# A change to a kernel

A Trainium2 kernel in raw Bass. Each change is traced through the code before it is run; then its result is given, and at the end why.

## The inputs

From the reference program:

~~~python
D_MODEL = 1024
BATCH = 1
SEQ = 512
DEPTH = 1
N_META = 16
BLOCK = 128
LEAD = BLOCK
FOX_HD = 64
FOX_HEADS = D_MODEL // FOX_HD
FOX_W = FOX_HEADS * FOX_HD
RET_HEADS = 4
RET_DK = D_MODEL // (2 * RET_HEADS)
RET_DV = 2 * RET_DK
RET_QK = RET_HEADS * RET_DK
RET_V = RET_HEADS * RET_DV
D_FF = ((8 * D_MODEL // 3 + 127) // 128) * 128
IN_SIZES = (FOX_W, FOX_W, FOX_W, FOX_HEADS, RET_QK, RET_QK, RET_V, RET_V, D_MODEL, D_MODEL)
N_IN = sum(IN_SIZES)
IN_SPLITS = [int(s) for s in np.cumsum(IN_SIZES)[:-1]]
EPS = 1e-6
GN_EPS = 1e-5
ROPE_BASE = 10000.0
FORGET_BIAS_INIT = 3.0
NEG = -1e30
_first_inputs = first_inputs
_narrow_inputs = first_inputs
DEPTH_2 = 2
GRID_W = 64
CTX_LEN = 256
HEAD_DIM = 64
NA_HEADS = 6
NA_WIN_R = 8
NA_WIN_C = 16
SG_GROUPS = 4
SG_CHUNK = 128
GQA_Q_HEADS = 6
GQA_KV_HEADS = 2
Q_BLOCK = 128
ROPE_THETA = 10000.0
D_A = NA_HEADS * HEAD_DIM
D_B = SG_GROUPS * HEAD_DIM
D_C = GQA_Q_HEADS * HEAD_DIM
D_MIX = D_A + D_B + D_C
N_MOD = 6
def setup_inputs(seed=0):
    out = dict(first_inputs(seed))
    for name, value in second_inputs(seed + 1).items():
        if name != "x":
            out[name + "_2"] = value
    return out
def setup_inputs(seed=0):
    import zlib
    import numpy as np
    out = dict(_drawn_inputs(seed))
    spreads = {}
    factors = {'b_mod_2': 4.01,
     'rpb_2': 34.637,
     'b_s_2': 35.327,
     'g_sgu_2': 39.426,
     'g_q_2': 8.0,
     'g_k_2': 8.0,
     'g_out_2': 8.0}
    for name, (base, spread) in spreads.items():
        noise = np.random.default_rng([zlib.crc32(name.encode()), seed]).standard_normal(out[name].shape)
        drawn = base * np.exp(spread * noise) if base else spread * noise
        out[name] = jnp.asarray(drawn.astype(out[name].dtype))
    for name, factor in factors.items():
        out[name] = (out[name] * factor).astype(out[name].dtype)
    return out
~~~

## The kernel

This version passes the check below. Parts that the changes do not touch are left out, as marked.

~~~python
import concourse.bass as bass
from concourse import mybir
import numpy as np
F32 = mybir.dt.float32
F32R = mybir.dt.float32r
BF16 = mybir.dt.bfloat16
U16 = mybir.dt.uint16
ACT = mybir.ActivationFunctionType
ALU = mybir.AluOpType
AX = mybir.AxisListType.X
D = 1024
KT = 8
# ... lines 13 to 37 left out
        self.sem, self.step, self.n, self.at, self.known = sem, step, 0, {}, False
    def did(self, *keys):
        self.n += self.step
        for k in keys:
            self.at[k] = self.n
        return self.sem, self.step
    def here(self, key):
        self.at[key] = self.n
    def of(self, key):
        return self.sem, self.at[key] if self.known else 0
# ... lines 48 to 50 left out
    def then_inc(self, sem, step):
        return self
# ... lines 53 to 57 left out
    def activation(self, *a, **k):
        return Counted()
    def tensor_tensor(self, *a, **k):
        return Counted()
# ... lines 62 to 81 left out
    def wait_ge(self, *a, **k):
        return None
    def preload_act_table_set(self, *a):
        return None
class Shared:
    def __init__(self, nc, A, out):
        self.nc, self.A, self.out = nc, A, out
        self.order, self.bank_of, self.slot, self.before, self.opened, self.attends = [], {}, {}, {}, {}, {}
# ... lines 90 to 95 left out
        self.pool = Signal(nc.alloc_semaphore("pool_results"))
# ... lines 97 to 100 left out
        self.copied = [[Signal(nc.alloc_semaphore(f"copied_{x}{i}"), 16) for x in ("high", "low")] for i in range(2)]
# ... lines 102 to 109 left out
    def load(self, key):
        if key not in self.loads:
            self.loads[key] = Signal(self.nc.alloc_semaphore("load_" + "_".join(map(str, key))), 16)
        return self.loads[key]
    def at(self, name, shape, dt, offset):
        assert offset % 32 == 0, (name, offset)
        size = 2 if dt in (BF16, U16) else 4
        for s in shape[1:]:
            size *= s
        assert BASE + offset + size <= 229368, (name, offset + size)
        t = self.nc.alloc_sbuf_tensor_at("r_" + name, shape, dt, offset=BASE + offset)
        return t, (offset + size + 31) // 32 * 32
    def buffers(self):
        at = self.at
# ... lines 124 to 138 left out
        self.SQ1, _ = at("SQ1", [128, 8, T1], F32, P0)
        self.XC1, _ = at("XC1", [128, 8, T1], F32, p)
# ... lines 141 to 144 left out
        CR1, _ = at("CR1", [128, 2, 1024], F32, p)
# ... lines 146 to 176 left out
        self.LF, _ = at("LF", [16, 5, T1], F32, P1)
        self.YAs, self.YBs, self.MX = [None, None], [None, None], [None, None]
        self.M1, p = at("M1", [128, 8, TX], F32, P1)
        self.MX[0], _ = at("MXh", [128, 8, TX], F32R, p)
        self.YA, _ = at("YA", [128, 8, TX], F32, P1)
# ... lines 182 to 187 left out
        self.MX[1], _ = at("MXl", [128, 8, TX], F32R, p)
        p = self.weight_slots("mixed", 3, P2)
        self.PAm, _ = at("PAm", [128, 3, 264], F32, p)
        self.X2, self.O, self.H3 = [None, None], [None, None], [None, None]
        self.X2[0], P4 = at("X2h", [128, 8, 768], F32R, P0)
        self.SQ2, _ = at("SQ2", [128, 8, 768], F32, P0)
        self.OT, _ = at("OT", [128, 6, 1024], F32, P0)
# ... lines 195 to 199 left out
        self.XC2, _ = at("XC2", [128, 8, 768], F32, P5)
        assert CR2e <= P5
# ... lines 202 to 206 left out
        assert pm <= TOP
        CR3, p = at("CR3", [128, 1024], F32, p)
        self.JK, p = at("JK", [128, 1024], F32, p)
        assert p <= TOP
        self.CR = [(CR1[:, 0, :], CR1[:, 1, :]), (CR2[:, :], CR3[:, :])]
        self.weight_slots("top", 3, TOP)
        self.QC, p = at("QC", [128, 3, 768], F32, P4)
# ... lines 214 to 219 left out
        assert p <= P5
        self.ZV, p = at("ZV", [128, 6, 256], F32, P6)
        self.GS, p = at("GS", [128, 256], F32, p)
        self.WS, p = at("WS", [128, 4, 128], F32, p)
        self.BM, P7 = at("BM", [128, 768], F32, p)
# ... lines 225 to 236 stand in the diff
        assert p <= P6
    def weight_slots(self, name, n, p):
        h, p = self.at(f"W{name}h", [128, n, 1024], F32R, p)
        l, p = self.at(f"W{name}l", [128, n, 1024], F32R, p)
        for i in range(n):
            self.slots.append((name, h[:, i, :], l[:, i, :]))
# ... lines 243 to 266 left out
    def plans(self):
# ... lines 268 to 289 left out
        for l in range(2):
            nb = [c_, a_, b_] if l == 0 else [a_, b_]
            add(f"a{l}", [c_, a_, b_], lambda k, c, l=l: mod(l, 1, k, c), lambda k, c, l=l: mod(l, 0, k, c),
                self.X2, 16, self.XC2, self.SQ2, self.PA, self.norms["d0"].ended if l else into_0,
# ... lines 294 to 304 left out
        self.norms["d0"].pair(self.norms["a1"])
# ... lines 306 to 323 left out
    def qk_out(self, l, s, c):
        dst, nm, m, chs, g, mul = qk_item(l, s)
        c0, n = chs[c]
        t = {"QA": self.QA, "KA": self.KA, "QC": self.QC, "KC": self.KC}[dst]
        return t[:, m, c0 - 16:c0 - 16 + n]
    def qk_third(self, l, s, c):
        c0, n = self.norms[f"a{l}"].chunks[c]
        dst, nm, m, chs, g, mul = qk_item(l, s)
        t = {"QA": self.QA, "KA": self.KA, "QC": self.QC, "KC": self.KC}[dst]
# ... lines 333 to 341 left out
class Norm:
    def __init__(self, p, id, chunks, scale, bias, dst, off, XC, SQ, PA, ready, needs):
        self.id, self.chunks, self.scale, self.bias, self.dst, self.off = id, chunks, scale, bias, dst, off
        self.XC, self.SQ, self.PA, self.ready, self.needs, self.p = XC, SQ, PA, ready, needs, p
# ... lines 346 to 352 left out
        self.bmean, self.bvar = s[:, m, 16:17], s[:, m, 17:18]
# ... lines 354 to 384 left out
    def out(self, i, k):
        return [(self.p.pool if k >= 4 else self.p.dve, ("low", self.id, i, k // 4))]
# ... lines 387 to 420 left out
QK_ITEMS = [("QC", "qc", 0, "gq", 0.125), ("QA", "qa", 0, None, 0.125), ("KC", "kc", 0, "gk", 1.0),
            ("QA", "qa", 1, None, 0.125), ("QC", "qc", 1, "gq", 0.125), ("QA", "qa", 2, None, 0.125),
            ("KA", "ka", 0, None, 1.0), ("QC", "qc", 2, "gq", 0.125), ("KA", "ka", 1, None, 1.0),
# ... lines 424 to 443 left out
def stacked_fox(p, h):
    by = [p.act, p.dve] if h in FOX_OWN else p.copied[h % 2]
    return [(p.act, ("sk_high", h)), (p.pool, ("sq_low", h)), (p.pool, ("sk_low", h)), (by[0], ("sk_twice", h)),
# ... lines 447 to 465 left out
    return [(t, c) for s in range(14) for t, f, c in qk_steps(l, s) if f == "mean"]
def qk_slot(l, s, c):
    return qk_means(l).index((s, c)) % 2
def qk_before(l, s, c):
# ... lines 470 to 478 stand in the diff
    out = []
    for s in range(len(tiles) + lag * (chunks - 1)):
        out += [(tiles[s - lag * c], c) for c in range(chunks) if 0 <= s - lag * c < len(tiles)]
    return out
def ffn_items(f, lag, gate, others=()):
    tiles = []
    for ci, (j0, nj) in enumerate(CH):
        for j in range(j0, j0 + nj):
            tiles += [("fa", j, 8), ("fb", j, 8)]
# ... lines 488 to 490 left out
    for i, x in enumerate(items):
        out.append(x)
        while n < len(others) and n * (len(items) - 24) < (i - 12) * len(others):
            out.append((others[n], 0, None))
# ... lines 495 to 510 left out
class Group:
    def __init__(self, tiles, chunks, lead, gate):
        self.tiles, self.chunks, self.lead, self.gate = tiles, chunks, lead, gate
        self.at = {c: 0 for c in chunks}
    def due(self, ready):
        low = min(self.at.values())
        for c in sorted(self.chunks, key=lambda c: (self.at[c], c)):
            i = self.at[c]
            if i < len(self.tiles) and i - low < self.lead and ready(self.gate(c)):
# ... lines 520 to 525 left out
def woven(items, chains):
    t, pos, out = 0.0, 0, []
    at = [x[2] if x[1] is None else None for x in chains]
    todo = [list(x[0]) for x in chains]
    def ready(j):
        return j is None or (not todo[j] and at[j] is not None and at[j] <= t)
    while pos < len(items) or any(todo):
        due = [j for j in range(len(chains)) if todo[j] and at[j] is not None and at[j] <= t]
        if due:
            j = min(due, key=lambda j: at[j])
            s, took, later = todo[j].pop(0)
            out.append(s)
            if s[0] == "root" and s[1].then is None:
                out.append(("apply", *s[1:]))
# ... lines 540 to 543 left out
        if isinstance(x, Group):
# ... lines 545 to 547 left out
            x = x.due(ready)
        elif x is not None:
            if ready(x[2]):
# ... lines 551 to 553 left out
        if x is not None:
            out.append(x[0])
# ... lines 556 to 564 left out
def first_sequence(p):
# ... lines 566 to 570 left out
    items.append((("bar", "mix"), 0, 3))
    for s in range(4):
        items.append((("rk", s, 1), 2.8, 3))
        if s >= 2:
            items.append((("radd", s - 2), 0, None))
        if s >= 1:
            items.append((("rturn", s - 1), 0.9, None))
    items.append((("close", "values"), 0, None))
    begin = [(("square", n1, 0), 1.0, 0.9), (("square", n1, 1), 1.0, 0.0), (("ahead", 0), 0.0, 0.0),
             (("guess", n1, 0), 0.5, 0.0), (("newton", n1, 0), 0.0, 0.0), (("guess", n1, 1), 0.5, 0.0),
             (("apply", n1, 0), 0.0, 7.0), (("ahead", 2), 0.0, 0.0)]
    chains = [(begin, None, 8.0), ([(("newton", n1, 1), 0.0, 0.0), (("apply", n1, 1), 0.0, 7.5), (("ahead", AHEAD), 0.0, 0.0)], None, 19.5)]
# ... lines 583 to 620 left out
def latent_sequence(p, l):
# ... lines 622 to 642 left out
            tiles += [(("fa", f), j, 8), (("fb", f), j, 8)]
# ... lines 644 to 648 left out
    chains = [(chain([b], c), ("oo", l, 7, c), 2.0) for c in range(nc)]
    ends = [("fo", f, (2, 7), c) for c in range(nc)]
    if l == 0:
        items.append((("open", "latent", [(p.mm, ("fo", "g0", 2, 7, 2))]), 0, None))
# ... lines 653 to 668 left out
class Unit:
    def __init__(self, n, h, i, half, blocks, ready, out, add=(), bias=None, keys=()):
        self.n, self.h, self.i, self.half, self.blocks, self.ready, self.keys = n, h, i, half, blocks, ready, keys
        self.out, self.add, self.bias, self.hooks, self.head_done = out, add, bias, [], False
class FoxUnits:
    def __init__(self, p):
        self.p, self.id, self.l, self.units, self.joined, self.lag, self.slots = p, "fox", None, [], True, 2, 4
        late = fox_steps(False)
        for h in range(16):
            sel, v = p.SEL[:, h, :].bitcast(BF16), h // 2 * 128
            for i in range(4):
# ... lines 680 to 687 left out
                keys = [(0, max(256, min(n, 512)), 0)] + ([(512, n, 512)] if n > 512 else [])
                d = Unit(n, h, i, h % 2,
                         [16 + 128 * j for j in range(i + 1)],
                         stacked_fox(p, h) + [(p.dve, "cumulated")], None, add, None, keys)
                d.head_done = i == 3
                d.hooks = [("fox", *x[1:]) for x in late if x[0] == 4 * h + i]
                self.units.append(d)
# ... lines 695 to 700 left out
    def turned(self, d):
# ... lines 702 to 724 left out
class LatentUnits:
    def __init__(self, p, l):
# ... lines 727 to 730 left out
        for n, h in enumerate(HEADS):
            kh = h if h < 6 else 3 * (h // 3)
            ready = [(p.dve if h == 6 else p.pool, ("sq_low", l, h)), (p.act, ("sk_high", l, kh)),
                     (p.pool, ("sk_low", l, kh)), *second_keys(p, l, kh)]
            head = []
            for i in range(nz):
                if h < 6:
                    V, half, col = p.VA[:, :, h // 2 * 128:h // 2 * 128 + 128], h % 2, h * 64
                    context = [V[:, 3, :], V[:, 4, :]]
                else:
                    V, half, col = p.VC, (h - 6) // 3, 640 + (h - 6) * 64
                    context = [V[:, 4, :], V[:, 5, :]]
                out, bias = p.OT[:, i, col:col + 64], None
                if i >= 4:
                    m, keys, blocks = 256, [(0, 256, 512)], [(0, 128, context[0]), (128, 128, context[1])]
                elif h >= 6:
                    m, keys = 768, [(0, 512, 0), (512, 768, 512)]
                    blocks = [(128 * j, 128, V[:, j, :]) for j in range(6)]
                else:
                    m, keys = 512, [(0, 256, [0, 64, 192, 256][i]), (256, 512, 512)]
                    blocks = [[(64, 128, V[:, 0, :]), (0, 64, V[0:64, 5, :])],
                              [(0, 128, V[:, 0, :]), (128, 128, V[:, 1, :])],
                              [(0, 128, V[:, 1, :]), (128, 128, V[:, 2, :])],
                              [(64, 128, V[:, 2, :]), (192, 64, V[0:64, 6, :])]][i]
# ... lines 755 to 761 stand in the diff
            self.last[h] = len(self.units) - 1
            if h < 5:
                head[0].hooks.append(("bias_load", h + 1))
                head[3].hooks.append(("bias_add", h + 1))
            if n < 11:
                head[0].hooks.append(("keys", HEADS[n + 1]))
                head[1].hooks.append(("queries", HEADS[n + 1]))
            if 1 <= h <= 4:
                for i in range(4):
                    j = 4 * (h - 1) + i
                    if j < 2 * nz:
                        head[i].hooks.append(("squares", j // 2, 1 + j % 2))
            if h == 11:
                head[3].hooks.append(("bias_add", 0))
            if h == 5:
                head[0].hooks.append(("root", 6, 18))
                for i in (1, 2, 3):
                    for j in range(nz)[2 * i - 2:2 * i]:
                        head[i].hooks += [("scale", j, 1), ("scale", j, 2)]
        self.units[nz].hooks.append(("gate_guess",))
        self.units[nz + 1].hooks.append(("gate_root",))
        for i in range(nz):
            self.units[i].hooks.append(("gate_stats", i))
            self.units[nz + 1 + i].hooks.append(("gate_scale", i))
            self.units[nz + 3 + i].hooks.append(("gating", i))
            self.units[nz + 3 + i].hooks.append(("gated", i))
    def qk(self, d, a, z):
        p, s, ks, c = self.p, d.h % 2, key_slot(d.h), d.i * 128
        return p.QSA[:, s, c:c + 128], p.KSA[:, ks, a:z], p.KLA[:, ks, a:z]
    def exps(self, u, a, z):
        return self.p.PbA[:, u % 3, a:z]
class Engine:
    def __init__(self, p):
        self.p = p
    def begin(self, e):
        self.e, self.used, self.next, self.fin, self.tile, self.partial = e, 0, 0, set(), {}, []
        self.look = AHEAD
    def get(self, name, idx, cols, raw=False):
        i = self.used
        self.used += 1
        if len(self.p.order) == i:
            self.p.order.append((name, idx, cols, raw))
        assert self.p.order[i] == (name, idx, cols, raw)
# ... lines 805 to 810 left out
        order, before = self.p.order, self.p.before
# ... lines 812 to 822 left out
    def partial_sum(self, N, kind, i):
        n = len(self.partial)
        self.partial.append((kind, N.id, i))
# ... lines 826 to 833 left out
class TensorE(Engine):
    def begin(self, e):
        super().begin(e)
        self.mark, self.bank, self.free, self.divided = self.p.mm, 0, [[] for _ in range(8)], False
# ... lines 838 to 858 left out
    def fill(self, key, b=None):
# ... lines 860 to 864 left out
        for _ in range(n):
# ... lines 866 to 899 left out
    def lin(self, name, idx, kt, X, off, chunks, key, freed, ready=None, first=0):
# ... lines 901 to 915 left out
    def lin_tok(self, name, g, X, tiles, key, freed, ready=None):
# ... lines 917 to 935 left out
    def tile_item(self, name, idx, kt, X, off, at, key, freed, first, last, ready=None, start=0):
# ... lines 937 to 1010 left out
            self.features(p.OT, tiles, (f,), ("of", l, ci), lambda f: (p.dve, ("of", l, ci, f)),
                          lambda f: [(p.scaled_by(f)[0], ("scaled", l, tiles[-1], p.scaled_by(f)[1]))])
# ... lines 1013 to 1022 left out
            self.tile_item(f"w2_{nm}", (l, m), 8, p.X2, 16, N.chunks[c], ("qk3", l, s, c),
                           (p.act, ("qk3", l, s, c)), first, last, self.entered(N, c))
# ... lines 1025 to 1073 left out
        x, before = self.partial_sum(N, kind, i)
# ... lines 1075 to 1107 left out
        xc, before = self.partial_sum(N, "crosses", i)
        xs, before = self.partial_sum(N, "squares", i)
# ... lines 1110 to 1148 left out
    def features(self, src, tiles, cols, key, freed, ready=None):
# ... lines 1150 to 1232 left out
    def project(self, which, m, i, k0, k1):
# ... lines 1234 to 1236 left out
        if i == 0 and k0 == 0:
            self.half = self.get("w_f" + which, (m,), 1024)
            e.wait_ge(*p.lo.of(self.half))
# ... lines 1240 to 1268 left out
    def scores(self, A, u):
# ... lines 1270 to 1276 left out
        for a, z, k in d.keys:
            extra = [x for x in d.add if a <= x[2] < z]
            q, high, low = A.qk(d, k, k + z - a)
# ... lines 1280 to 1286 left out
    def turned(self, A, u):
# ... lines 1288 to 1407 left out
class ScalarE(Engine):
    def begin(self, e):
        super().begin(e)
        self.mark, self.logs, self.row = self.p.act, False, {}
    def split(self, i):
# ... lines 1413 to 1419 left out
        e.activation(p.w(i, cols)[0], p.Wf[:, i % NW, 0:cols], ACT.Copy).then_inc(*p.hi.did(i))
# ... lines 1421 to 1435 left out
    def step(self, what, *a):
# ... lines 1437 to 1502 left out
        elif what == "qk":
# ... lines 1504 to 1506 left out
            e.wait_ge(*p.mm.of(("qk3", l, s, c)))
            src = p.psb(p.bank(("qk3", l, s, c)), 256)
# ... lines 1509 to 1518 left out
    def evacuate(self, N, kind, key, i, scale=32.0):
        p, e = self.p, self.e
        x, before = self.partial_sum(N, kind, i)
# ... lines 1522 to 1524 left out
        e.activation(N.PA[:, x, 0:N.n(i)], p.psb(p.bank((key, N.id, i)), N.n(i)), ACT.Copy, scale=scale).then_inc(
# ... lines 1526 to 1543 left out
    def guess_of(self, y, x, eps, key):
        e, act = self.e, self.p.act
        self.log_tables()
        e.activation(y, x, ACT.Ln, bias=eps).then_inc(*act.did((*key, "ln")))
# ... lines 1548 to 1563 left out
    def first_applied(self, N, i):
        p, e = self.p, self.e
        for g in (0, 1):
            e.wait_ge(*p.dve.of(("xn", N.id, i, g)))
            for k in range(4 * g, 4 * g + 4):
                e.activation(N.h(i, k), N.h(i, k), ACT.Identity, bias=N.bias(k, 0), scale=N.scale(k, 0)).then_inc(
                    *p.act.did(("end", N.id, i, k)))
    def second_applied(self, N, i, g):
# ... lines 1572 to 1577 left out
        for k in range(4 * g, 4 * g + 4):
            e.activation(M.xc(i, k), M.xc(i, k), ACT.Identity, bias=M.bias(k, c), scale=M.scale(k, c)).then_inc(
                *p.act.did(("end", M.id, i, k)))
        e.wait_ge(*p.act.of(("end", M.id, i, 4 * g + 3)))
        e.activation(M.to4(i, g, 0), M.xc4(i, g), ACT.Copy).then_inc(*p.act.did(("high", M.id, i, g)))
    def apply(self, N, i):
# ... lines 1584 to 1587 left out
        for g in (0, 1):
# ... lines 1589 to 1598 left out
            e.activation(N.to4(i, g, 0), N.xc4(i, g), ACT.Copy).then_inc(*p.act.did(("high", N.id, i, g)))
    def silu(self, f, j, c):
        p, e = self.p, self.e
        e.wait_ge(*p.mm.of(("fa", f.tag, j, c)))
# ... lines 1603 to 1605 left out
        e.activation(f.tm(c), p.psb(p.bank(("fa", f.tag, j, c)), f.chunks[c][1]), ACT.Silu).then_inc(
            *p.act.did(("silu", f.tag, j, c)))
    def hidden_high(self, f, j, c):
# ... lines 1609 to 1614 left out
        e.activation(f.hidden(j - j0, c)[0], f.tm(c), ACT.Copy).then_inc(*p.act.did(("hid_high", f.tag, j, c)))
    def rotated(self, s, c):
# ... lines 1617 to 1619 left out
        e.activation(p.rot(s, c), p.psb(p.bank(("rot", s, c)), n), ACT.Copy).then_inc(*p.act.did(("rot", s, c)))
    def retention(self):
# ... lines 1622 to 1632 left out
        for u in range(17):
# ... lines 1634 to 1642 left out
            if u >= 1:
# ... lines 1644 to 1646 left out
                e.activation(p.YT[:, i, h * 256:h * 256 + 256], p.psb(p.bank(("ro", u - 1)), 256), ACT.Copy).then_inc(
# ... lines 1648 to 1652 left out
    def values_out(self, dst, key, n, base, meta=False):
        p, e = self.p, self.e
        for i in range(1, n, 2):
            e.wait_ge(*p.mm.of((*key, i)))
            e.activation(dst[:, i, base:base + 256], p.psb(p.bank((*key, i)), 256), ACT.Copy).then_inc(
                *p.act.did((*key, i)))
    def fox(self):
# ... lines 1660 to 1663 left out
        for c, (c0, n) in enumerate(TWO):
            e.wait_ge(*p.mm.of(("ff", c)))
            e.activation(z[:, c0:c0 + n], p.psb(p.bank(("ff", c)), n, 16), ACT.Identity,
                         bias=p.vec("bf")[0:16]).then_inc(*p.act.did(("ff", c)))
# ... lines 1668 to 1698 left out
    def project(self, which, m, i, k0, k1):
# ... lines 1700 to 1711 left out
        e.activation(o, p.psb(p.bank(("pr", which, m, i)), n), ACT.Copy).then_inc(*p.act.did(("pr", which, m, i)))
        e.wait_ge(*p.act.of(("pr", which, m, i)))
        before = fox_before(which, m, i)
# ... lines 1715 to 1723 left out
        before = fox_before(which, m, i)
# ... lines 1725 to 1727 left out
    def stack(self, h):
# ... lines 1729 to 1736 left out
        e.activation(p.QS[r0:r0 + 64, s, :], q, ACT.Copy).then_inc(*p.act.did(("sq_high", h)))
        e.activation(p.KS[r0:r0 + 64, s, :], k, ACT.Copy).then_inc(*p.act.did(("sk_high", h)))
        if h in FOX_OWN:
            e.activation(p.KS[o:o + 64, s, :], k, ACT.Copy).then_inc(*p.act.did(("sk_twice", h)))
    def attention(self, A):
        self.log_tables()
        n = len(A.units)
        for u in range(n + A.lag):
# ... lines 1745 to 1747 left out
            if u >= A.lag:
                self.turned(A, u - A.lag)
            if u < n:
                self.exp(A, u)
    def exp(self, A, u):
# ... lines 1753 to 1759 left out
        e.activation(A.exps(u, 0, n), p.psb2(p.bank(("a", A.id, u)), 0, n), ACT.Exp,
                     bias=p.SM[:, u % 4:u % 4 + 1], accum_out=p.SM[:, 4 + u % 4:5 + u % 4]).then_inc(
            *p.act.did(("exp", A.id, u)))
    def turned(self, A, u):
# ... lines 1764 to 1766 left out
        n = 128 * len(d.blocks)
        e.wait_ge(*p.mm.of(("b", A.id, u)))
        if A.joined:
            if d.h >= 1:
                e.wait_ge(*p.mm.of(("c", A.id, d.h - 1)))
            whole, rest = A.turned(d)
            e.activation(whole, p.psb2(b, 0, n), ACT.Copy).then_inc(*p.act.did())
            e.activation(rest, p.psb2(b, 512, 640, NMETA), ACT.Copy).then_inc(*p.act.did(("pt", A.id, u)))
# ... lines 1775 to 1777 left out
        e.activation(A.PT[:, u % 2, 0:n], p.psb2(b, 0, n), ACT.Copy).then_inc(*p.act.did(("pt", A.id, u)))
    def hook(self, A, f, *a):
# ... lines 1780 to 1783 left out
        elif f == "keys":
            self.latent_keys(A.l, *a)
# ... lines 1786 to 1793 left out
    def halves(self, src, dst, key):
        p, e = self.p, self.e
        for k in range(8):
            e.activation(dst[:, k, :], src[:, k, :], ACT.Copy).then_inc(*p.act.did((*key, k)))
    def mix(self):
        p, e = self.p, self.e
        for br, (wg, wo, Y, S, G) in enumerate((("w_ga", "w_of", p.YAs, p.YA, p.GT),
# ... lines 1801 to 1803 left out
            for m in range(8):
# ... lines 1805 to 1810 left out
                e.activation(G[:, m % 2, :], p.psb(p.bank(("gate", br, m, 0))), ACT.Sigmoid,
                             bias=p.vec("bgate", 8 * br + m)).then_inc(*p.act.did(("gate", br, m)))
                if br:
# ... lines 1814 to 1816 left out
                    e.activation(p.MX[0][:, m, :], p.M1[:, m, :], ACT.Copy).then_inc(*p.act.did(("mhigh", m)))
            if br == 0:
                self.bar("m1")
    def projections(self, l):
        p, e = self.p, self.e
        for s in range(3, 16):
            if s < 10:
                dst, nm, m, chs, g, mul = qk_item(l, s)
                self.lin(f"w2_{nm}", (l, m))
            elif s < 14:
                self.lin("w2_v", (l, s - 10))
# ... lines 1828 to 1833 stand in the diff
                    o, src = p.qk_out(l, s, c), p.psb(p.bank(("qk", l, s, c)), n)
                    if n == 512:
                        o, src = by_columns(o), by_rows(src)
                    e.activation(o, src, ACT.Copy,
                                 scale=mul if g is None else 1.0).then_inc(*p.act.did(("qk", l, s, c)))
            elif s < 14:
                m = s - 10
                e.wait_ge(*p.mm.of(("v", l, m, 0)))
                e.activation(by_columns(p.VT[:, m, 0:512]), by_rows(p.psb(p.bank(("v", l, m, 0)))),
                             ACT.Copy).then_inc(*p.act.did(("v", l, m, 0)))
# ... lines 1844 to 1853 left out
    def value_tiles(self, l, m):
# ... lines 1855 to 1857 left out
        if m == 3:
            e.activation(p.VC[:, 4:6, :], p.psb2(b, 512, 768).rearrange("p (t n) -> p t n", n=128),
                         ACT.Copy).then_inc(*p.act.did(("vt", l, m)))
            return
        e.activation(p.VA[:, 4, m * 128:m * 128 + 128], p.psb2(b, 512, 640), ACT.Copy).then_inc(*p.act.did())
        e.activation(p.VA[0:64, 5:7, m * 128:m * 128 + 128],
                     p.psb2(b, 640, 896, 64).rearrange("p (t n) -> p t n", n=128), ACT.Copy).then_inc(
# ... lines 1865 to 1869 left out
    def head_square(self, l, s, c):
# ... lines 1871 to 1873 left out
        before = qk_before(l, s, c)
        if before:
            e.wait_ge(*p.mm.of(("hm", *before)))
        e.activation(p.SQA[:, qk_slot(l, s, c), 0:n], p.qk_out(l, s, c), ACT.Square).then_inc(
            *p.act.did(("hsq", l, s, c)))
        e.wait_ge(*p.mm.of(("hm", l, s, c)))
        if qk_means(l).index((s, c)) > 0:
            e.wait_ge(*p.dve.of(("hs", l, *qk_means(l)[qk_means(l).index((s, c)) - 1])))
        self.guess(p.RS[:, 1, 0:n], p.psb(p.bank(("hm", l, s, c)), n), 1e-6, ("hguess", l, s, c))
    def latent_queries(self, l, h):
        p, e = self.p, self.e
# ... lines 1885 to 1890 stand in the diff
        o, s = 64 - key_rows(h), key_slot(h)
        e.activation(p.KSA[o:o + 64, s, :], p.head_keys(h), ACT.Copy).then_inc(*p.act.did(("sk_twice", l, h)))
    def free_of(self, l, h):
        n, A = HEADS.index(h), self.p.latent_units[l]
        if n >= 2:
            self.e.wait_ge(*self.p.mm.of(("a", A.id, A.last[HEADS[n - 2]])))
    def latent_keys(self, l, h):
        p, e = self.p, self.e
        if key_rows(h) is not None:
            self.free_of(l, h)
            r, s = key_rows(h), key_slot(h)
            e.activation(p.KSA[r:r + 64, s, :], p.head_keys(h), ACT.Copy).then_inc(*p.act.did(("sk_high", l, h)))
# ... lines 1903 to 1907 left out
    def group_squares(self, l, i, g):
# ... lines 1909 to 1915 left out
        e.activation(p.SQ3[:, 0:z - a], p.OT[:, i, a:z], ACT.Square,
# ... lines 1917 to 1921 left out
    def group_scale(self, l, i, g):
# ... lines 1923 to 1925 left out
        e.activation(o, o, ACT.Copy, scale=p.SM[:, 72 + 6 * g + i:73 + 6 * g + i]).then_inc(
            *p.act.did(("scaled", l, i, g)))
    def latent_attention(self, l):
        p = self.p
# ... lines 1930 to 1937 stand in the diff
        self.fence(f"att{l}")
    def output_high(self, l, ci, f):
        p, e = self.p, self.e
        c0, n = QS[l][ci]
        e.wait_ge(*p.mm.of(("of", l, ci, f)))
        o, src = p.O[0][:, f, c0 - 16:c0 - 16 + n], p.psb(p.bank(("of", l, ci, f)), n)
        if n == 512 and f not in (3, 4):
            o, src = by_rows(o), by_columns(src)
        e.activation(o, src, ACT.Copy, scale=p.vec(f"gout{l}", f)).then_inc(*p.act.did(("of_high", l, ci, f)))
    def program(self, e):
        self.begin(e)
# ... lines 1949 to 1963 left out
class VectorE(Engine):
    def begin(self, e):
        super().begin(e)
        self.mark = self.p.dve
    def split(self, i):
# ... lines 1969 to 1972 left out
        e.tensor_tensor(l, p.Wf[:, i % NW, 0:cols], h.bitcast(F32), ALU.subtract).then_inc(*p.lo.did(i))
# ... lines 1974 to 1988 left out
    def step(self, what, *a):
        p, e = self.p, self.e
        if what in ("fa", "fb"):
            f, j, c = a
            first, last = f.ends(c)
            idx = (j if what == "fa" else NFF + j,)
# ... lines 1995 to 2054 left out
        elif what == "vc":
# ... lines 2056 to 2058 left out
            e.tensor_copy(p.VT[:, m, 512:768], p.psb(p.bank(("v", l, m, 1)), 256)).then_inc(*p.dve.did(("v", l, m, 1)))
# ... lines 2060 to 2089 left out
    def newton(self, x, y, t, ready, mul, key):
        e, dve = self.e, self.p.dve
        e.wait_ge(*ready)
# ... lines 2093 to 2098 left out
    def centre(self, N, i):
# ... lines 2100 to 2102 left out
        for g in (0, 1):
            e.tensor_tensor(N.xc4(i, g), N.h4(i, g), N.wide(p.psb(b, N.n(i)), i), ALU.subtract).then_inc(
# ... lines 2105 to 2113 left out
    def moments(self, N, last):
# ... lines 2115 to 2117 left out
        e.tensor_reduce(N.bvar if last else N.bmean, p.psb(p.bank(key), 8), AX, ALU.add).then_inc(*dve.did(key))
        e.wait_ge(*dve.of(key))
        if not last:
            e.tensor_scalar(N.b1, p.vec8(N), N.bmean, None, ALU.subtract).then_inc(*dve.did(("b1", N.id)))
# ... lines 2122 to 2124 left out
        e.tensor_scalar(N.bvar, N.bvar, N.then.eps, None, ALU.add).then_inc(*dve.did(("bvar2", N.id)))
# ... lines 2126 to 2131 left out
    def first_root(self, N, i):
# ... lines 2133 to 2144 left out
        e.tensor_tensor(u, ggzz, u, ALU.subtract).then_inc(*dve.did(k("gvar")))
# ... lines 2146 to 2158 left out
    def second_root(self, N, i):
# ... lines 2160 to 2163 left out
        e.tensor_scalar(x, v, N.bvar, None, ALU.add).then_inc(*dve.did(("eps2", N.id, i)))
# ... lines 2165 to 2167 left out
    def second_applied(self, N, i, g):
# ... lines 2169 to 2171 left out
        e.scalar_tensor_tensor(M.xc4(i, g), N.h4(i, g), N.bmean, N.wide(N.row(i, 1), i), ALU.subtract,
                               ALU.subtract).then_inc(*dve.did(("xs", M.id, i, g)))
# ... lines 2174 to 2176 left out
        if g == 1:
            e.wait_ge(*p.act.of(("high", M.id, i, 0)))
            e.tensor_tensor(M.to4(i, 0, 1), M.xc4(i, 0), M.to4(i, 0, 0).bitcast(F32), ALU.subtract).then_inc(
                *dve.did(("low", M.id, i, 0)))
    def apply(self, N, i):
# ... lines 2182 to 2191 left out
        if N.dst is not None:
            e.wait_ge(*p.act.of(("high", N.id, i, 0)))
            e.tensor_tensor(N.to4(i, 0, 1), N.xc4(i, 0), N.to4(i, 0, 0).bitcast(F32), ALU.subtract).then_inc(
# ... lines 2195 to 2213 left out
    def output_residual(self, l, m, c):
# ... lines 2215 to 2221 left out
        e.wait_ge(*p.mm.of(("oo", l, m, c)))
        e.scalar_tensor_tensor(hk, p.psb(p.bank(("oo", l, m, c)), n), p.mod(l, 2, m, 1 if c0 == 528 else 0), hk,
                               ALU.mult, ALU.add).then_inc(*p.dve.did(("ores", l, m, c0)))
# ... lines 2225 to 2242 left out
    def rope_add(self, dst, rt, key):
# ... lines 2244 to 2246 left out
        e.tensor_tensor(dst, dst, rt, ALU.add).then_inc(*p.dve.did(("turned", *key)))
# ... lines 2248 to 2296 left out
    def ret_norm(self, u):
# ... lines 2298 to 2311 left out
        for j in range(4):
            yt = p.YT[:, j, h * 256:h * 256 + 256]
            e.tensor_scalar(yt, yt, p.AG[:, h, j, 0:1], y[:, j:j + 1], ALU.subtract, ALU.mult).then_inc(
                *p.dve.did(("gn", h, j)))
    def fox(self):
# ... lines 2317 to 2323 left out
        e.scalar_tensor_tensor(s_, u_, -1.0, az, ALU.add, ALU.subtract).then_inc(*dve.did("f2"))
# ... lines 2325 to 2331 left out
        e.tensor_tensor(r_, r_, s_, ALU.subtract).then_inc(*dve.did("f5"))
        e.wait_ge(*dve.of("f5"))
        e.scalar_tensor_tensor(r_, z, 0.0, r_, ALU.min, ALU.subtract).then_inc(*dve.did("f6"))
# ... lines 2335 to 2344 left out
        e.tensor_tensor(s_, s_, p.CP[0:16, :], ALU.subtract).then_inc(*dve.did("f11"))
# ... lines 2346 to 2350 left out
        e.tensor_tensor(s_, s_, u_, ALU.subtract).then_inc(*dve.did("f14"))
# ... lines 2352 to 2376 left out
    def stack(self, h):
# ... lines 2378 to 2381 left out
        e.tensor_tensor(p.KL[o:o + 64, s, :], p.K[r0:r0 + 64, m % 2, :], p.KS[r0:r0 + 64, s, :].bitcast(F32),
                        ALU.subtract).then_inc(*p.dve.did(("sk_low", h)))
# ... lines 2384 to 2392 left out
        before = fox_before(which, m, i)
# ... lines 2394 to 2420 left out
    def maximum(self, A, u):
# ... lines 2422 to 2427 left out
        if d.bias is not None:
            e.wait_ge(*p.pool.of(("bias", A.id, d.h)))
            e.tensor_tensor(p.psb2(b, 0, 256), p.psb2(b, 0, 256), d.bias, ALU.add).then_inc(
# ... lines 2431 to 2459 left out
    def outputs(self, A, u):
# ... lines 2461 to 2464 left out
        e.tensor_scalar(d.out, p.psb2(p.bank(("c", A.id, u)), 64 * d.half, 64 * d.half + 64),
# ... lines 2466 to 2492 left out
    def lows(self, src, Y, key, high):
        p, e = self.p, self.e
        for k in range(8):
            e.wait_ge(*p.act.of((*high, k)))
            e.tensor_tensor(Y[1][:, k, :], src[:, k, :], Y[0][:, k, :].bitcast(F32), ALU.subtract).then_inc(
                *p.dve.did((*key, k)))
    def mix(self):
        p, e = self.p, self.e
        for br, (wg, wo, Y, S, G) in enumerate((("w_ga", "w_of", p.YAs, p.YA, p.GT),
# ... lines 2502 to 2504 left out
            for m in range(8):
# ... lines 2506 to 2518 left out
                e.tensor_tensor(p.MX[1][:, m, :], p.M1[:, m, :], p.MX[0][:, m, :].bitcast(F32),
                                ALU.subtract).then_inc(*p.dve.did(("mlow", m)))
            if br == 0:
                self.bar("m1")
    def projections(self, l):
        p, e = self.p, self.e
        for s in range(3, 16):
            if s < 10:
                dst, nm, m, chs, g, mul = qk_item(l, s)
                self.lin(f"w2_{nm}", (l, m))
            elif s < 14:
                self.lin("w2_v", (l, s - 10))
# ... lines 2531 to 2536 stand in the diff
                e.wait_ge(*p.mm.of(("vt", l, m)))
                e.tensor_copy(o, p.psb(p.bank(("vt", l, m))).rearrange("p (t n) -> p t n", n=128)).then_inc(
                    *p.dve.did(("vt", l, m)))
        self.bar(f"qkv{l}")
    def tick(self, l, s):
        p = self.p
        for t, f, c in qk_steps(l, s):
# ... lines 2544 to 2547 left out
            elif f == "turn":
                self.rope(512, 0, p.CSA, p.RTA[:, 0, 0:512], ("x", l, t),
                          [(p.dve, ("turned", "x", l, {2: 0, 4: 2, 7: 4}[t]))] if t else
# ... lines 2551 to 2553 left out
    def head_mean(self, l, s, c):
# ... lines 2555 to 2557 left out
        e.tensor_scalar(p.RS[:, 0, 0:n], p.psb(p.bank(("hm", l, s, c)), n), 1e-6, None, ALU.add).then_inc(
            *p.dve.did(("hm", l, s, c)))
    def head_rms(self, l, s, c):
# ... lines 2561 to 2564 left out
        e.wait_ge(*p.dve.of(("hm", l, s, c)))
        self.newton(x, r, y, p.act.of(("hguess", l, s, c)), mul, ("hrsqrt", l, s, c))
        o = p.qk_out(l, s, c)
        e.scalar_tensor_tensor(o, o, p.vec(f"{g}{l}"), r, ALU.mult, ALU.mult).then_inc(*p.dve.did(("hs", l, s, c)))
# ... lines 2569 to 2577 stand in the diff
        o = 64 - r
        e.wait_ge(*p.act.of(("sk_high", l, h)))
        e.tensor_tensor(p.KLA[o:o + 64, s, :], p.head_keys(h), p.KSA[r:r + 64, s, :].bitcast(F32),
                        ALU.subtract).then_inc(*p.dve.did(("sk_low", l, h)))
# ... lines 2582 to 2595 left out
    def gate_scale(self, l, i):
        p, e = self.p, self.e
        zv = p.ZV[:, i, :]
        e.tensor_scalar(zv, zv, p.SM[:, 48 + 2 * i:49 + 2 * i], p.SM[:, 60 + i:61 + i], ALU.subtract,
# ... lines 2600 to 2616 left out
        self.newton(p.SM[:, 32 + a:32 + z], p.SM[:, 72 + a:72 + z], p.SM[:, 50 + a:50 + z],
                    p.act.of(("ggroup", l, a)), 1.0, ("gr", l, a))
        p.dve.here(("grecip", l, a))
    def latent_attention(self, l):
# ... lines 2621 to 2627 stand in the diff
        nz = 6 - 2 * l
        x, y = p.SM[:, 32:32 + nz], p.SM[:, 90:102].rearrange("p (i c) -> p i c", c=2)
        e.wait_ge(*p.dve.of(("gag", l, nz - 1)))
        e.tensor_tensor(x, y[:, 0:nz, 0], y[:, 0:nz, 0], ALU.mult).then_inc(*p.dve.did(("gmean", l)))
# ... lines 2632 to 2639 left out
    def output_low(self, l, ci, f):
# ... lines 2641 to 2644 left out
        high = p.O[0][:, f, c0 - 16:c0 - 16 + n].bitcast(F32)
        src = p.psb(p.bank(("of", l, ci, f)), n)
        if n == 512 and f not in (3, 4):
            o, high, src = by_rows(o), by_rows(high), by_columns(src)
        e.scalar_tensor_tensor(o, src, p.vec(f"gout{l}", f), high, ALU.mult, ALU.subtract).then_inc(
            *p.dve.did(("of", l, ci, f)))
    def program(self, e):
        self.begin(e)
# ... lines 2653 to 2663 left out
class PoolE(Engine):
    def begin(self, e):
        super().begin(e)
# ... lines 2667 to 2670 left out
    def step(self, what, *a):
        p, e = self.p, self.e
        if what == "fb":
# ... lines 2674 to 2677 left out
            e.tensor_tensor(hl, f.tm(c), hh.bitcast(F32), ALU.subtract).then_inc(*p.pool.did(("hid", f.tag, j, c)))
# ... lines 2679 to 2710 left out
    def lows(self, N, i):
# ... lines 2712 to 2714 left out
        e.wait_ge(*p.act.of(("high", N.id, i, 1)))
        e.tensor_tensor(N.to4(i, 1, 1), N.xc4(i, 1), N.to4(i, 1, 0).bitcast(F32), ALU.subtract).then_inc(
            *p.pool.did(("low", N.id, i, 1)))
# ... lines 2718 to 2768 left out
    def stack(self, h):
# ... lines 2770 to 2772 left out
        e.wait_ge(*p.act.of(("sq_high", h)))
        e.wait_ge(*p.pool.so_far())
        e.tensor_tensor(p.QS[o:o + 64, s, :], p.Q[r0:r0 + 64, m % 2, :], p.QS[r0:r0 + 64, s, :].bitcast(F32),
                        ALU.subtract).then_inc(*p.pool.did(("sq_low", h)))
        e.wait_ge(*p.act.of(("sk_high", h)))
        e.wait_ge(*p.pool.so_far())
        e.tensor_tensor(p.KL[r0:r0 + 64, s, :], p.K[r0:r0 + 64, m % 2, :], p.KS[r0:r0 + 64, s, :].bitcast(F32),
                        ALU.subtract).then_inc(*p.pool.did(("sk_low", h)))
# ... lines 2781 to 2784 left out
    def hook(self, A, f, *a):
# ... lines 2786 to 2789 left out
        elif f == "keys":
            self.latent_low_keys(A.l, *a)
# ... lines 2792 to 2809 left out
        for t, f, c in qk_steps(l, s):
            if f == "turn":
                self.rope(p.qk_out(l, t, c), p.CSA[:, 0, 0:512], ("x", l, t))
# ... lines 2813 to 2818 stand in the diff
        r0 = 64 * (h % 2)
        o, nq = 64 - r0, 768 - 256 * l
        q = (p.QA if h < 6 else p.QC)[r0:r0 + 64, h % 6 // 2, 0:nq]
        e.wait_ge(*p.act.of(("sq_high", l, h)))
        e.wait_ge(*p.pool.so_far())
        e.tensor_tensor(p.QSA[o:o + 64, h % 2, 0:nq], q, p.QSA[r0:r0 + 64, h % 2, 0:nq].bitcast(F32),
                        ALU.subtract).then_inc(*p.pool.did(("sq_low", l, h)))
    def latent_low_keys(self, l, h):
        p, e = self.p, self.e
        if key_rows(h) is not None:
            r, s = key_rows(h), key_slot(h)
            e.wait_ge(*p.act.of(("sk_high", l, h)))
            e.wait_ge(*p.pool.so_far())
            e.tensor_tensor(p.KLA[r:r + 64, s, :], p.head_keys(h), p.KSA[r:r + 64, s, :].bitcast(F32),
                            ALU.subtract).then_inc(*p.pool.did(("sk_low", l, h)))
# ... lines 2834 to 2838 left out
    def bias_add(self, A, h):
# ... lines 2840 to 2844 left out
        e.tensor_tensor(b, b, p.BM[:, :], ALU.add).then_inc(*p.pool.did(("bias", A.id, h)))
# ... lines 2846 to 2853 left out
        o = p.OT[:, i, GR[1][0]:GR[1][1]]
        e.wait_ge(*p.dve.of(("grecip", l, 6)))
        e.wait_ge(*p.pool.so_far())
        e.tensor_scalar(o, o, p.SM[:, 78 + i:79 + i], None, ALU.mult).then_inc(*p.pool.did(("scaled", l, i, 1)))
# ... lines 2858 to 2864 stand in the diff
        self.moments(l)
    def program(self, e):
        self.begin(e)
        p = self.p
# ... lines 2869 to 2881 left out
class SyncE(Engine):
# ... lines 2883 to 2904 left out
    def second_keys(self, l):
        p, e = self.p, self.e
        for n, h in enumerate(HEADS):
            if key_rows(h) is not None and h != 6:
# ... lines 2909 to 2911 left out
                e.dma_start(p.KSA[o:o + 64, s, :].bitcast(F32), p.KSA[r:r + 64, s, :].bitcast(F32)).then_inc(
# ... lines 2913 to 2916 left out
    def program(self, e):
        self.begin(e)
# ... lines 2919 to 2960 left out
def _consts():
# ... lines 2962 to 2977 left out
    half = 64
# ... lines 2979 to 3014 left out
    at, parts = 0, {}
# ... lines 3016 to 3035 left out
        at = 0
# ... lines 3037 to 3088 left out
~~~

## The check

Each version is built for the chip and then run in the instruction-level simulator with its race detector on. The run must end, and the outputs must be finite and agree with the reference within bounds. A version can fail by a data race, a semaphore race, a deadlock, NaN or inf, wrong values, a read of memory that it has not written, or a refusal by the build. The simulator fills memory that was never written with NaN and refuses most reads of bytes that still belong to an earlier tile.

## Change 1, to the kernel above

~~~diff
--- before.py
+++ after.py
@@ -225,12 +225,12 @@
         self.CSA, p = at("CSA", [128, 2, 512], F32, P7)
         self.SQA, p = at("SQA", [128, 2, 512], F32, p)
         self.RTA, p = at("RTA", [128, 1, 512], F32, p)
-        self.VT, _ = at("VT", [128, 4, 768], F32, p)
+        self.VT, pv = at("VT", [128, 4, 768], F32, P7)
         self.PTA, p = at("PTA", [128, 2, 768], F32, P7)
         self.SQ3, p = at("SQ3", [128, 384], F32, p)
-        self.KSA, p = at("KSA", [128, 2, 768], F32R, p)
+        self.VC, p = at("VC", [128, 6, 128], F32, p)
+        self.KSA, p = at("KSA", [128, 2, 768], F32R, pv)
         self.KLA, p = at("KLA", [128, 2, 768], F32R, p)
-        self.VC, p = at("VC", [128, 6, 128], F32, p)
         self.BR, p = at("BR", [128, 2, 768], F32, P5)
         self.PbA, p = at("PbA", [128, 3, 768], F32, p)
         self.QSA, p = at("QSA", [128, 2, 768], F32R, p)
@@ -470,9 +470,9 @@
     n = qk_means(l).index((s, c)) - 2
     return (l, *qk_means(l)[n]) if n >= 0 else None
 FILL = {("fa", "f1", 0, 0): 7, ("yb", 6): 4, ("mean", "a0", 1): 11, ("mu", "a0", 2): 13, ("hm", 0, 0, 0): 2,
-        ("hm", 0, 0, 1): 4, ("a", "l0", 0): 9, ("oo", 0, 0, 0): 2, ("bvar", "d0"): 16, ("fa", "g0", 0, 1, 4): 5,
+        ("hm", 0, 0, 1): 4, ("a", "l0", 0): 2, ("oo", 0, 0, 0): 2, ("bvar", "d0"): 16, ("fa", "g0", 0, 1, 4): 5,
         ("fa", "g0", 0, 2): 17, ("fa", "g0", 0, 2, 4): 3, ("var", "d0", 1): 5, ("mean", "d0", 2): 13,
-        ("qk3", 1, 2, 2): 20, ("qk3", 1, 2, 2, 4): 3, ("hm", 1, 0, 0): 2, ("a", "l1", 0): 8, ("oo", 1, 0, 0): 2,
+        ("qk3", 1, 2, 2): 20, ("qk3", 1, 2, 2, 4): 3, ("hm", 1, 0, 0): 2, ("a", "l1", 0): 2, ("oo", 1, 0, 0): 2,
         ("mu", "b1", 1): 6, ("square", "b1", 1): 3, ("var", "b1", 1): 8, ("fa", "g1", 0, 1): 21,
         ("fa", "g1", 0, 1, 4): 3, ("square", "d1", 1): 5}
 def lagged(tiles, chunks, lag):
@@ -755,7 +755,8 @@
                     blocks = blocks + [(256, 128, context[0]), (384, 128, context[1])]
                     b = 256 * [0, 1, 1, 2][i]
                     bias = p.BR[:, h % 2, b:b + 256]
-                head.append(Unit(m, h, i, half, blocks, ready, out, (), bias, keys))
+                begin = [(p.dve, ("sq_begin", l)), *ready[1:]] if h == 6 and i == 0 else ready
+                head.append(Unit(m, h, i, half, blocks, begin, out, (), bias, keys))
                 if h in (5, 11):
                     self.out_by[i, 0 if h == 5 else 2] = len(self.units) + i
             self.units += head
@@ -1828,6 +1829,11 @@
             else:
                 self.lin_tok("w2_z", l * 2 + s - 14)
             self.tick(l, s)
+            if s == 14:
+                e.wait_ge(*p.dve.of(("hs", l, 2, 1)))
+                e.wait_ge(*p.dve.of(("turned", "x", l, 2)))
+                self.latent_keys(l, 6)
+                self.latent_second_keys(l, 6)
             if s < 10:
                 for c, (c0, n) in enumerate(own_chunks(l, s)):
                     e.wait_ge(*p.mm.of(("qk", l, s, c)))
@@ -1885,6 +1891,10 @@
         r0, nq = 64 * (h % 2), 768 - 256 * l
         self.free_of(l, h)
         q = (p.QA if h < 6 else p.QC)[r0:r0 + 64, h % 6 // 2, 0:nq]
+        if h == 6:
+            e.activation(p.QSA[0:64, 0, 0:128], q[:, 0:128], ACT.Copy).then_inc(*p.act.did(("sq_begin", l)))
+            e.activation(p.QSA[0:64, 0, 128:nq], q[:, 128:nq], ACT.Copy).then_inc(*p.act.did(("sq_high", l, h)))
+            return
         e.activation(p.QSA[r0:r0 + 64, h % 2, 0:nq], q, ACT.Copy).then_inc(*p.act.did(("sq_high", l, h)))
     def latent_second_keys(self, l, h):
         p, e = self.p, self.e
@@ -1930,8 +1940,6 @@
         self.fence(f"qkv{l}")
         self.sq_last = None
         self.latent_queries(l, 6)
-        self.latent_keys(l, 6)
-        self.latent_second_keys(l, 6)
         self.attention(p.latent_units[l])
         self.bar(f"att{l}")
     def output(self, l):
@@ -2531,6 +2539,8 @@
             else:
                 self.lin_tok("w2_z", l * 2 + s - 14)
             self.tick(l, s)
+            if s == 14:
+                self.latent_low_keys(l, 6)
             if 11 <= s < 15:
                 m = s - 11
                 o = p.VA[:, 0:4, m * 128:m * 128 + 128] if m < 3 else p.VC[:, 0:4, :]
@@ -2569,9 +2579,11 @@
     def latent_low_queries(self, l, h):
         p, e = self.p, self.e
         nq = 768 - 256 * l
-        e.wait_ge(*p.act.of(("sq_high", l, h)))
-        e.tensor_tensor(p.QSA[64:128, 0, 0:nq], p.QC[0:64, 0, 0:nq], p.QSA[0:64, 0, 0:nq].bitcast(F32),
-                        ALU.subtract).then_inc(*p.dve.did(("sq_low", l, h)))
+        for a, z, high, low in ((0, 128, ("sq_begin", l), ("sq_begin", l)),
+                                (128, nq, ("sq_high", l, h), ("sq_low", l, h))):
+            e.wait_ge(*p.act.of(high))
+            e.tensor_tensor(p.QSA[64:128, 0, a:z], p.QC[0:64, 0, a:z], p.QSA[0:64, 0, a:z].bitcast(F32),
+                            ALU.subtract).then_inc(*p.dve.did(low))
     def latent_low_keys(self, l, h):
         p, e = self.p, self.e
         r, s = key_rows(h), key_slot(h)
@@ -2621,7 +2633,6 @@
         p = self.p
         self.fence(f"qkv{l}")
         self.latent_low_queries(l, 6)
-        self.latent_low_keys(l, 6)
         self.attention(p.latent_units[l])
     def output(self, l):
         p, e = self.p, self.e
@@ -2813,6 +2824,7 @@
     def projections(self, l):
         for s in range(3, 16):
             self.tick(l, s)
+        self.latent_low_keys(l, 6)
         self.bar(f"qkv{l}")
     def latent_low_queries(self, l, h):
         p, e = self.p, self.e
@@ -2858,7 +2870,6 @@
     def latent_attention(self, l):
         p = self.p
         self.fence(f"qkv{l}")
-        self.latent_low_keys(l, 6)
         self.bias_load(p.latent_units[l], 0)
         self.attention(p.latent_units[l])
         self.bar(f"att{l}")
~~~

### Trace

1. The diff in order.
   - Layout: `VT` moves to `P7`, `VC` follows `SQ3`, and `KSA`/`KLA` start at `pv`.
   - `FILL`: two counts become 2.
   - `LatentUnits`: the first unit of head 6 waits for `("sq_begin", l)` instead of `("sq_low", l, 6)`.
   - ScalarE `projections`: at s == 14, two waits on VectorE, then the keys of head 6 into `KSA`.
   - ScalarE `latent_queries`: the high copy for head 6 is split at column 128.
   - ScalarE `latent_attention`: its two key calls go.
   - VectorE `projections`: `latent_low_keys(l, 6)` at s == 14.
   - VectorE `latent_low_queries`: the subtraction is split at column 128.
   - VectorE `latent_attention`: its key call goes.
   - PoolE: the low keys move from after the fence to the end of `projections`, before the bar.

2. Bytes from P7, old layout: `CSA` 0–4096, `SQA` 4096–8192, `RTA` 8192–10240, `VT` 10240–22528. Attention had `PTA` 0–6144, `SQ3` 6144–7680, `KSA` 7680–13824, `KLA` 13824–19968, `VC` 19968–23040. New layout: `VT` 0–12288, `VC` 7680–10752, `KSA` 12288–18432, `KLA` 18432–24576. The end grows by 1536 bytes. `P6`, on which P7 rests, and BASE are in left-out lines, so a total cannot be formed. All starts are multiples of 32.

3. Does the new `KSA`/`KLA` collide with `VT` while the transposes still read it? `VT` ends at 12288 and `KSA` begins there. The early key writes touch no byte of `VT`, `VC` or `RTA`. That is what the move achieves.

4. Are the keys complete when copied? Item 2 is `("KC", "kc", 0, "gk", 1.0)`. ScalarE at s == 14 waits for `("hs", l, 2, 1)` and `("turned", "x", l, 2)`, the context chunk and the rotated first chunk. VectorE and Pool subtract after `("sk_high", l, h)`, which follows them. The values are final.

5. Can the early key calls deadlock? VectorE at s == 14 waits for ScalarE's `sk_high`, issued right after ScalarE's tick(14). ScalarE waits there for item 2, finished on VectorE far earlier. Pool calls it after tick(15), before its bar. No cycle appears in these lines.

6. Query split: ScalarE writes `QSA[0:64, 0, 0:128]` as `sq_begin`, then 128:nq as `sq_high`, with nq = 768 or 512. VectorE waits for each and writes rows 64:128. Unit 0 reads c = 0 to 128 and has `begin = [(p.dve, ("sq_begin", l)), *ready[1:]]`, keeping all the key conditions. Unit 1 uses `ready` with VectorE's `sq_low`. VectorE's operands are SBUF, as before the split. Each engine's own Signal holds its own `sq_begin`. This is complete.

7. Is `VC` safe at 7680–10752? It overlaps `SQA`'s tail, `RTA` and `VT` rows m = 2 (6144–9216) and m = 3 (9216–12288). The VectorE evacuation waits for `("vt", l, 3)`. The Trainium skill (TensorE) states that matmuls complete in program order, so earlier transposes have finished reading. `PTA` and `SQ3` end at 7680, so attention does not overwrite `VC`.

8. `VT` against `CSA`, `SQA`, `RTA` in one phase. Row m = 0 is bytes 0–3072. Its ScalarE write is `by_columns(p.VT[:, m, 0:512])`, bytes 0–2048, exactly `CSA[:, 0, :]`. The VectorE write `p.VT[:, m, 512:768]` takes 2048–3072, the front half of `CSA[:, 1, :]`. The old placement after `RTA` kept all of these apart.

9. Who reads `CSA` late? Pool: `self.rope(p.qk_out(l, t, c), p.CSA[:, 0, 0:512], ("x", l, t))`. VectorE: `self.rope(512, 0, p.CSA, ...)`. Turns exist for t = 0, 2, 4, 7, by `{2: 0, 4: 2, 7: 4}[t]`. Tile 7 is evacuated in iteration s = 7 after tick(7), so its squares begin no earlier than tick(8). Mean, root and turn follow. The schedule `qk_steps` is left out, but its scan goes to s = 13.

10. What holds ScalarE's write at s = 10? The printed lines are `e.wait_ge(*p.mm.of(("v", l, m, 0)))` and the activation. There is no wait for Pool's cosine multiply nor for `("turned", "x", l, 7)`. The new VectorE waits stand at s == 14, after all four rows of `VT` are written, and name item 2 only. So any order must come indirectly, through TensorE or another chain of waits.

11. Does TensorE supply it? Its wait for the low split of the weight orders some earlier VectorE work, and bank reuse does too. Splits run ahead of use, and a bank freed before tile 7's turn proves nothing about Pool. Pool's multiply reaches another engine through `rope_add` on VectorE, after the product. For row 0 the chain would need tile 7's `turned` finished before the value matmul starts; no printed line asks for that.

12. `SQA` differs: its last reader is the head-mean matmul on TensorE. If that is issued ahead of the value tile, the `mm` wait covers it for the rows over 4096–8192. `RTA` is read and written by VectorE. Rows 2 and 3 come after VectorE evacuations whose banks TensorE must reclaim, so their chance of order is better. The middle row m = 1 covers 3072–6144, including the last quarter of `CSA`.

13. Layer turnover: `PTA` already overwrote `CSA` in layer 0, so the table had to be loaded again for layer 1. The exposure is only within the projection phase.

14. `FILL` counts change filler matmuls only; their target banks are in left-out lines. With the keys earlier, fewer are requested, and no value depends on them in the printed lines.

15. Weighing: the key and query moves hold together. The riskiest access is `VT` row 0 over the cosine table while Pool may be using it for tile 7. The only printed protection is an indirect chain, with the schedule left out. If tile 7 turns by about tick 9 and its completion is inherited, this pair is ordered; otherwise the race detector meets unordered accesses before any value comparison. The forecast is a data race, with real uncertainty from the hidden schedule.

Verdict before the run: it fails with a data race (chance of passing: 39 in 100).

### Result

The version failed with a data race.

~~~text
RaceCondition: Single-core race (core 0)
READ(r_CSA_143) without proper synchronization with prior op WRITE(r_VT_146) which is Activation instruction #993, but this READ is only synchronized with Activation instructions through #988.
Prior Instruction I-5241 : ACT Activation wait:S[matmuls]>=697 out=[dt.float32@r_VT_146_set:[[3072, 128], [1, 8], [8, 64]]] in=[dt.float32@PS_set+3072:[[4096, 128], [1, 512]], 0, 1, 0] func=ActivationFunctionType.Copy  update:S[scalar_results]++1
Current Instruction I-2028 :  PL TensorTensor wait:S[matmuls]>=698 out=[dt.float32@r_QC_131_set+1536:[[2304, 128], [1, 512]]] in=[dt.float32@r_QC_131_set+1536:[[2304, 128], [1, 512]], dt.float32@r_CSA_143_set:[[1024, 128], [1, 512]]] op=AluOpType.mult  update:S[pool_results]++1
~~~

## Trying a fix

Steps 8 to 11 found it: Activation #993 (`matmuls` >= 697) writes `VT` row 0 over `CSA[:, 0, :]`; I-2028 (`matmuls` >= 698), Pool's cosine multiply on `QC` row 2, tile 7, knows Activation only through #988. `VT` must leave `P7`; tables die before the early keys, so keys fit there.

~~~diff
--- before.py
+++ after.py
@@ -226,10 +226,10 @@
         self.SQA, p = at("SQA", [128, 2, 512], F32, p)
         self.RTA, p = at("RTA", [128, 1, 512], F32, p)
-        self.VT, pv = at("VT", [128, 4, 768], F32, P7)
-        self.PTA, p = at("PTA", [128, 2, 768], F32, P7)
+        self.VT, _ = at("VT", [128, 4, 768], F32, p)
+        self.KSA, p = at("KSA", [128, 2, 768], F32R, P7)
+        self.KLA, p = at("KLA", [128, 2, 768], F32R, p)
+        self.PTA, p = at("PTA", [128, 2, 768], F32, p)
         self.SQ3, p = at("SQ3", [128, 384], F32, p)
         self.VC, p = at("VC", [128, 6, 128], F32, p)
-        self.KSA, p = at("KSA", [128, 2, 768], F32R, pv)
-        self.KLA, p = at("KLA", [128, 2, 768], F32R, p)
         self.BR, p = at("BR", [128, 2, 768], F32, P5)
         self.PbA, p = at("PbA", [128, 3, 768], F32, p)
@@ -1833,4 +1833,6 @@
                 e.wait_ge(*p.dve.of(("hs", l, 2, 1)))
                 e.wait_ge(*p.dve.of(("turned", "x", l, 2)))
+                e.wait_ge(*p.dve.of(("turned", "x", l, 7)))
+                e.wait_ge(*p.mm.of(("vt", l, 0)))
                 self.latent_keys(l, 6)
                 self.latent_second_keys(l, 6)
~~~

`VT` returns to 10240-22528, clear of `CSA`, `SQA` and `RTA`. `KSA` takes 0-6144 and `KLA` 6144-12288; the added waits cover the last turn and the transposes of `VT` row 0, and `sk_high` passes them on to VectorE and Pool. `VC` regains its old bytes and the end falls to 23040. The new risks are the layer 1 reload of `CSA`, now over `KSA`, and left-out readers. They weigh less than the closed overlap. Chance of passing: 77 in 100.

The patched version passed the check.

The run confirms that the patched layout and waits pass; the patched version was not run on a chip. It cures the fault: `VT` leaves the tables, and the early keys and the split queries stay. A wait for tile 7's turn before row 0 of `VT` was not tried, so the run does not show that `VT` had to leave `P7`. It gives up keys clear of the tables: `KSA` and `KLA` now lie over them, so the copy waits for tile 7's turn. That this turn falls early enough rested on the left-out `qk_steps`. No added wait names the last head-mean matmul that reads `SQA`, which the keys also overlap; that it comes early enough rested on left-out lines too. The wait for `("vt", l, 0)` was not tested alone.

## Why change 1 failed

The rule, from the message, is that overlapping accesses on two engines, at least one of them a write, must be ordered by a wait or by a chain of waits. The Trainium skill (the architecture overview) adds that engines run in parallel and meet only through semaphores. Before the change separate bytes protected these lines: `VT` began behind `RTA`. On a chip the failing version would be exposed to harm: Pool can multiply queries by value projections (not run).

The trace in hindsight. The forecast was right. Steps 8 to 11 decided it, and they hold. Steps 11 and 12 leaned on left-out lines for bank reuse, weight splits and the order of later rows; the result settles only row 0 against Pool's read, where the chain through TensorE gave no order. The doubts on rows 1 to 3, `SQA` and `RTA` stay open for the failing layout. In the patched version `VT` overlaps none of those tables; the keys do, but their first write comes after the wait for the last turn.

To carry over. When a buffer is moved onto a table of the same phase, find the table's last reader on every engine, and check that a wait or a chain of waits orders the new writer after that reader; the wait for its own matmul counts only if that matmul is itself ordered after the reader.
